# A change to a kernel

A Trainium2 kernel in raw Bass. Each change is traced through the code before it is run; then its result is given, and at the end why.

## The inputs

From the reference program:

~~~python
D_MODEL = 1024
BATCH = 1
SEQ = 256
DEPTH = 2
RMS_EPS = 1e-5
SSD_EXPAND = 2
SSD_INNER = SSD_EXPAND * D_MODEL
SSD_HEAD_DIM = 64
SSD_HEADS = SSD_INNER // SSD_HEAD_DIM
SSD_STATE = 128
SSD_GROUPS = 4
SSD_HPG = SSD_HEADS // SSD_GROUPS
SSD_CONV = 4
SSD_CHUNK = 128
SSD_CONV_CH = SSD_INNER + 2 * SSD_GROUPS * SSD_STATE
ATTN_HEAD_DIM = 128
ATTN_KV_HEADS = D_MODEL // ATTN_HEAD_DIM
ATTN_PATTERNS = ((128, 1), (512, 4), (2048, 16))
ATTN_N_PAT = len(ATTN_PATTERNS)
ATTN_Q_HEADS = ATTN_N_PAT * ATTN_KV_HEADS
ATTN_OUT = ATTN_KV_HEADS * ATTN_HEAD_DIM
ATTN_BLOCK = 128
ROPE_THETA = 500000.0
ROPE_DIM = ATTN_HEAD_DIM // 4
FFN_HIDDEN = -(-8 * D_MODEL // (3 * 256)) * 256
_SEGMENTS = (SSD_INNER, SSD_CONV_CH, SSD_HEADS, ATTN_Q_HEADS * ATTN_HEAD_DIM,
             ATTN_OUT, ATTN_OUT, D_MODEL, D_MODEL)
IN_SPLITS = tuple(int(s) for s in np.cumsum(_SEGMENTS)[:-1])
N_IN = int(sum(_SEGMENTS))
PLE_DIM = 256
MIX_WIDTH = D_MODEL
RET_HEAD_DIM = 128
def setup_inputs(seed=0):
    out = dict(first_inputs(seed))
    for name, value in second_inputs(seed + 1).items():
        if name != "x":
            out[name + "_2"] = value
    return out
def setup_inputs(seed=0):
    import zlib
    import numpy as np
    out = dict(_drawn_inputs(seed))
    spreads = {}
    factors = {'d_skip': 4.931,
     'ssd_norm': 2.779,
     'ret_norm_g_2': 5.82,
     'q_norm_g_2': 8.0,
     'k_norm_g_2': 8.0,
     'ple_norm_g_2': 4.488,
     'rel_bias_2': 6.977}
    for name, (base, spread) in spreads.items():
        noise = np.random.default_rng([zlib.crc32(name.encode()), seed]).standard_normal(out[name].shape)
        drawn = base * np.exp(spread * noise) if base else spread * noise
        out[name] = __import__('jax').numpy.asarray(drawn.astype(out[name].dtype))
    for name, factor in factors.items():
        out[name] = (out[name] * factor).astype(out[name].dtype)
    return out
~~~

## The kernel

This version passes the check below. Parts that the changes do not touch are left out, as marked.

~~~python
from contextlib import ExitStack
import numpy as np
import concourse.bass as bass
from concourse import mybir
F32 = mybir.dt.float32
F32R = mybir.dt.float32r
ALU = mybir.AluOpType
ACT = mybir.ActivationFunctionType
AX = mybir.AxisListType
P = 128
D = 1024
KD = D // P
S = 256
T = S // P
L = 2
INNER, GROUPS, STATE = 2048, 4, 128
HEADS = 32
HPG = HEADS // GROUPS
# ... lines 19 to 23 left out
NEG = -1e30
# ... lines 25 to 29 left out
RING = 3
# ... lines 31 to 43 left out
DOWN_AT = GU_AT + 2 * NGU
SINGLES = 4
DOWN_FULL = (KF - SINGLES) // 2
CHUNKS1 = DOWN_AT + DOWN_FULL + SINGLES
BLOCKS1 = DOWN_AT + KF // 2
assert CHUNKS1 % RING == 0
FULL_AT = DOWN_AT + SINGLES
PAIRED1 = (OUT_AT - 1, GU_AT - 1, CHUNKS1 - 1)
# ... lines 52 to 62 left out
BASE2 = L * CHUNKS1
C_MIX, C_FFN, C_CW, C_CB, C_SN = 0, 8, 16, 112, 136
C_DTB, C_AL, C_DS, C_WDT = 152, 184, 216, 248
N_PAR1 = C_WDT + KD * HEADS
# ... lines 67 to 73 stand in the diff
N_CONST1 = K_HEAD + HEADS
K_ROPE2 = 0
# ... lines 76 to 83 left out
        self.sem, self.base, self.n = sem, 0, 0
    def start(self, base):
        self.base, self.n = base, 0
    def then(self, eng, ins):
        ins.then_inc(self.sem, 1)
        self.n += 1
        eng.wait_ge(self.sem, self.base + self.n)
class Signal:
    def __init__(self, sem, per):
        self.sem, self.per = sem, per
    def at(self, layer, n):
        return layer * self.per + n
def bc(ap, *shape):
    return ap.to_broadcast([P, *shape])
def build(nc, stream, pars, const1, const2, onehot, relb, final_g, ple_g, w_x, out, rev):
    ctx = ExitStack()
    with ctx:
        def sb(name, shape, dt=F32):
            return ctx.enter_context(nc.sbuf_tensor(name, shape, dt))
        def sem(name):
            return ctx.enter_context(nc.semaphore(name))
        W = sb("w_raw", [P, RING, CH])
        WH = sb("w_high", [P, RING, CH], F32R)
        WL = sb("w_low", [P, RING, CH], F32R)
        h = sb("h", [P, T, D])
        uH = sb("u_high", [P, KD, S], F32R)
        uL = sb("u_low", [P, KD, S], F32R)
        b_at = nc.sbuf_base
        bH = sb("b_high", [P, 24, S], F32R)
        bL = sb("b_low", [P, 24, S], F32R)
        con_at = nc.sbuf_base
        con = sb("con", [P, N_CONST1])
        par = sb("par", [P, N_PAR])
# ... lines 117 to 124 stand in the diff
        adt_l = sb("adt_l", [P, T * HEADS], F32R)
        x_at = nc.sbuf_base
        X = sb("scratch", [P, 16384])
        ps = ctx.enter_context(nc.psum_tensor("ps", [P, 8, 512], F32))
# ... lines 129 to 134 stand in the diff
        head_of = con[:, K_HEAD:K_HEAD + HEADS]
        at = [0]
# ... lines 137 to 139 left out
            return X[:, start:start + n]
        def early(name, part, tile, n, dt=F32):
# ... lines 142 to 153 stand in the diff
        Y0 = cut(2048)
        Y = [Y0[:, i * 1024:(i + 1) * 1024].rearrange("p (t n) -> p t n", t=T) for i in range(2)]
        gate_a = Y0.rearrange("p (t n) -> p t n", t=T)
        btok = cut(512).rearrange("p (g n) -> p g n", g=GROUPS)
# ... lines 158 to 162 left out
        sg = Q0[:, 0:1024].rearrange("p (i t n) -> p i t n", i=2, t=T)
        ac = Q0[:, 1024:2048].rearrange("p (i t n) -> p i t n", i=2, t=T)
# ... lines 165 to 172 stand in the diff
        ev = [V0[:, i * 1024:(i + 1) * 1024].rearrange("p (t n) -> p t n", t=T) for i in range(2)]
        ev.append(Y[0])
# ... lines 175 to 181 left out
        cbm = M0.rearrange("p (t g l) -> p t g l", t=T, g=GROUPS)
# ... lines 183 to 185 left out
        at[0] = 0
# ... lines 187 to 191 left out
        kdec_c = con[:, K_KDEC:K_KDEC + 4]
# ... lines 193 to 212 left out
        msc = early("block_scores", 0, 4, 4 * (S + P))
        msc1 = msc[:, 0:4 * S].rearrange("p (h k) -> p h k", h=4)
        msc0 = msc[:, 4 * S:4 * (S + P)].rearrange("p (h k) -> p h k", h=4)
        mpT = early("block_probs_t", 0, 10, 4 * (S + P))
        mpT1 = mpT[:, 0:4 * S].rearrange("p (h k) -> p h k", h=4)
        mpT0 = mpT[:, 4 * S:4 * (S + P)].rearrange("p (h k) -> p h k", h=4)
        sg2 = early("embed_gate", 0, 16, T * D)[:, :].rearrange("p (t n) -> p t n", t=T)
        ple_gain = early("ple_gain", 1, 4, D)[:, :]
        dump = (rt[:, 0, :], rt[:, 1, :], rows2[:, 0, 0:512], rows2[:, 1, 512:1024])
        sq = early("squares", 1, 8, T * D)[:, :].rearrange("p (t n) -> p t n", t=T)
        assert max(used1, at[0]) <= 16384, (used1, at[0])
        sat = [0]
        def tiny(n):
            sat[0] += n
            return small[:, sat[0] - n:sat[0]]
        eps1, eps2 = tiny(1), tiny(1)
        ssum = tiny(T)
        rinv = tiny(T)
        squares4 = tiny(4)
        rinv_in = tiny(T)
        fix, scale2, rinv_g = tiny(T), tiny(T), tiny(T)
        gains = tiny(KD)
        rinv_ff = tiny(T)
        gsum = tiny(T)
        ginv = tiny(T)
        dt = tiny(T * HEADS)
        dtx, dta, dte, dtu, dtd, dtz, dtl = (tiny(T * HEADS) for _ in range(7))
        nega = tiny(HEADS)
        adt = tiny(T * HEADS)
        acum = tiny(3 * HEADS)
        nacum = tiny(T * HEADS)
        spare = tiny(8)
# ... lines 245 to 250 stand in the diff
        azi = tiny(T)
        head_ss = [tiny(T * 4) for _ in range(3)]
        head_mean = tiny(T * 4)
        mmax, mneg, mz = tiny(T * 4), tiny(T * 4), tiny(T * 4)
        ple_ss = tiny(T)
        assert sat[0] <= 1024
        w_loaded = [sem(f"w_loaded{i}") for i in range(RING)]
        high_ready = sem("high_ready")
        split_done = sem("split_done")
        products_done = sem("products_done")
        def signal(name, per):
            return Signal(sem(name), per)
# ... lines 263 to 268 left out
        cumt_ps = signal("cumt_ps", 1)
# ... lines 270 to 272 left out
        xt_ps = signal("xt_ps", GROUPS)
        row_ps = signal("row_ps", 2 * GROUPS)
        state_ps = signal("state_ps", GROUPS)
        yd_ps = signal("yd_ps", 2 * GROUPS)
        off_ps = signal("off_ps", GROUPS)
        yt_ps = signal("yt_ps", 2 * GROUPS)
# ... lines 279 to 300 left out
        cumt_out = signal("cumt_out", 1)
# ... lines 302 to 313 left out
        set_up = sem("set_up")
# ... lines 315 to 332 left out
        xdt_ready = signal("xdt_ready", GROUPS)
        ssd_m = signal("ssd_m", 2 * GROUPS)
        ssd_y = signal("ssd_y", 2 * GROUPS)
        y_scaled = signal("y_scaled", GROUPS)
        y_weighted = signal("y_weighted", 2 * GROUPS)
        conv_done = signal("conv_done", 6)
        y_ready = signal("y_ready", 2 * GROUPS)
        roped = signal("roped", 8)
        att_masked = signal("att_masked", 8)
        att_p = signal("att_p", 8)
        o_ready = signal("o_ready", 8)
# ... lines 344 to 350 stand in the diff
        ret_t_ps = signal("ret_t_ps", 2)
        rev_ps = sem("rev_ps")
# ... lines 353 to 414 left out
        def tok(t):
            return slice(t * P, (t + 1) * P)
        def four(ap):
            return ap.rearrange("p (j n) -> p j n", j=4)
# ... lines 419 to 421 left out
        def _(sp):
# ... lines 423 to 433 left out
            sp.dma_start(con[:, K_MASK:N_CONST1], const1[:, K_MASK:N_CONST1]).then_inc(masks_loaded, 16)
# ... lines 435 to 473 left out
        def _(pe):
# ... lines 475 to 478 left out
            def turn(o, i):
                return nc.tensor.transpose(o, i, ident)
# ... lines 481 to 495 left out
            def ffn_turn(l, q):
# ... lines 497 to 499 left out
                for j in range(4):
                    last = turn(ps[:, 4 + q, tok(j)], h[:, t, tok(4 * i + j)])
                last.then_inc(ffn_cols.sem, 1)
            def before(l, c):
                if c == 0:
                    start_turn(l, 2)
                if c == 2:
# ... lines 507 to 514 left out
                    for t in range(T):
                        last = nc.tensor.matmul(ps[:, 5, tok(t)], rinv_in[:, t:t + 1].to_broadcast([P, P]), ident,
                                                start=True, stop=True)
                    last.then_inc(rinv_ps.sem, 1)
                if c == 3:
                    pe.wait_ge(dtt_out.sem, dtt_out.at(l, 1))
                    pe.wait_ge(rinv_out.sem, rinv_out.at(l, 1))
                    for t in range(T):
                        last = nc.tensor.matmul(ps[:, 5, t * HEADS:(t + 1) * HEADS], dtT[0:HEADS, tok(t)],
                                                ident[0:HEADS, 0:HEADS], start=True, stop=True)
                    last.then_inc(dt_ps.sem, 1)
                if c == 6:
                    pe.wait_ge(ones_ready, 1)
                    pe.wait_ge(adt_ready.sem, adt_ready.at(l, 1))
                    for i, (m, t) in enumerate(((tri_r, 0), (tri_r, 1), (later_r, 0))):
                        o, a = ps[:, 5, i * HEADS:(i + 1) * HEADS], slice(t * HEADS, (t + 1) * HEADS)
                        nc.tensor.matmul(o, m[:, :], adt_h[:, a], start=True, stop=False)
                        last = nc.tensor.matmul(o, m[:, :], adt_l[:, a], start=False, stop=True)
# ... lines 533 to 539 stand in the diff
                    for g in range(GROUPS):
                        last = turn(ps[:, 4, tok(g)], BC[:, g, tok(0)])
                    last.then_inc(btok_ps.sem, 1)
                    for t in range(T):
                        for g in range(GROUPS):
# ... lines 545 to 547 left out
                for g, i in enumerate(XT):
                    if c == 2 * i + 5:
                        pe.wait_ge(conv_act.sem, conv_act.at(l, 3 + g))
                        if g == 0:
                            pe.wait_ge(btok_out.sem, btok_out.at(l, 1))
                            pe.wait_ge(cumt_out.sem, cumt_out.at(l, 1))
                        else:
                            pe.wait_ge(ssd_y.sem, ssd_y.at(l, 2 * g))
                        for t in range(T):
                            for j in range(4):
                                last = turn(ps[:, 4 + t, tok(j)], conv[:, j, tok(t)])
                        last.then_inc(xt_ps.sem, 1)
                    for t, at_c in ((0, 2 * i + 6), (1, 2 * i + 8)):
                        if c == at_c:
                            if t == 1:
                                pe.wait_ge(state_out.sem, state_out.at(l, g + 1))
                            elif g == 0:
                                pe.wait_ge(cb_masked.sem, cb_masked.at(l, 1))
# ... lines 566 to 578 stand in the diff
                        pe.wait_ge(ssd_exp.sem, ssd_exp.at(l, 2 * g + 1))
                        nc.tensor.matmul(ps[:, 6, :], btok[:, g, :], xds, start=True, stop=True).then_inc(state_ps.sem, 1)
                for g, i in enumerate(XT):
                    if c == 2 * i + 13:
                        pe.wait_ge(y_scaled.sem, y_scaled.at(l, g + 1))
                        if g < GROUPS - 1:
                            pe.wait_ge(xdt_ready.sem, xdt_ready.at(l, g + 2))
                        else:
                            pe.wait_ge(ssd_y.sem, ssd_y.at(l, 2 * GROUPS))
                        for t in range(T):
                            for j in range(4):
                                last = turn(ps[:, 4 + t, tok(j)], Y[g % 2][:, t, tok(j)])
                            last.then_inc(yt_ps.sem, 1)
                for g, i in enumerate(XT):
                    for t, at_c in ((0, 2 * i + 9), (1, 2 * i + 10)):
                        if c == at_c:
                            pe.wait_ge(ssd_m.sem, ssd_m.at(l, 2 * g + t + 1))
                            if g:
                                pe.wait_ge(y_weighted.sem, y_weighted.at(l, 2 * g))
                            for e in range(HPG):
                                last = nc.tensor.matmul(ps[:, 4 + t, e * HD:(e + 1) * HD], EM[t][:, e, :],
# ... lines 600 to 621 left out
                for n, s in enumerate(HEAD_AT):
                    hh = n % 4
                    if c == s:
                        pe.wait_ge(qk_out.sem, qk_out.at(l, 4 if n < 4 else 8))
                        if n == 0:
                            pe.wait_ge(y_weighted.sem, y_weighted.at(l, 2 * GROUPS))
# ... lines 628 to 637 left out
                for n, s in enumerate(HEAD_AT):
                    hh = n % 4
                    if c == s + 2:
# ... lines 641 to 645 left out
                        turn(ps[:, 7, tok(2)], sc1[:, tok(1)]).then_inc(pt_ps.sem, 1)
# ... lines 647 to 668 left out
            def by_rows(parts, banks, hi, lo, first, last_k, wait_for, between=None, t0_done=None):
# ... lines 670 to 681 left out
                last.then_inc(products_done, len(parts))
            def by_quarters(parts, banks, hi, lo, last_k, wait_for, quarter_done, turned):
                for q, (t, half) in enumerate(QUARTERS):
                    for slot, ks in parts:
# ... lines 686 to 691 left out
                        if q == 3:
                            last.then_inc(products_done, 1)
# ... lines 694 to 707 left out
            def chunk(l, c):
# ... lines 709 to 712 left out
                pe.wait_ge(split_done, l * CHUNKS1 + c + 1 + RING)
# ... lines 714 to 792 left out
                if c < SSD_AT or GU_AT <= c < DOWN_AT:
                    last.then_inc(products_done, 1)
# ... lines 795 to 898 left out
            def chunk2(l, c):
# ... lines 900 to 905 left out
                pe.wait_ge(split_done, BASE2 + n + 1 + RING)
                if c == PLE_AT:
                    pe.wait_ge(ple_split.sem, ple_split.at(l, 1))
                    for t in range(T):
# ... lines 910 to 915 left out
                        last.then_inc(*((ple_done.sem, 1) if t == 0 else (products_done, 1)))
                elif c < OUT2_AT:
# ... lines 918 to 935 left out
                    last.then_inc(products_done, 1)
# ... lines 937 to 963 left out
        def _(act):
            chain = scalar_chain
            def done(l, c, base=0):
                act.wait_ge(products_done, l * CHUNKS1 + c + 1 + RING)
            def split_high(l, c):
                n = D if DOWN_AT <= c < FULL_AT else CH
                act.wait_ge(w_loaded[c % RING], (l * (CHUNKS1 // RING) + c // RING + 1) * 16)
                act.wait_ge(products_done, l * CHUNKS1 + c + 1)
                nc.scalar.activation(WH[:, c % RING, 0:n], W[:, c % RING, 0:n], ACT.Copy).then_inc(high_ready, 1)
            def squared(q):
                t, i = QUARTERS[q]
                return nc.scalar.activation(rows[:, t, half_of(i)], h[:, t, half_of(i)], ACT.Square,
                                            accum_out=squares4[:, q:q + 1])
# ... lines 977 to 982 stand in the diff
            def ffn_to_high(l, q):
                act.wait_ge(ffn_weighted.sem, ffn_weighted.at(l, q + 1))
                high(q, colsF[:, q, :]).then_inc(ffn_high.sem, 1)
            act.dma_start(con[:, 0:K_MASK], const1[:, 0:K_MASK]).then_inc(late_loaded, 16)
            act.dma_start(par[:, :], pars[0:P, :]).then_inc(par_loaded, 16)
            act.wait_ge(set_up, 1)
            with act.Fori(0, L) as l:
                chain.start(l * SCH1)
                nc.scalar.activation(spare[:, 0:1], spare[:, 1:2], ACT.Copy)
# ... lines 992 to 1008 left out
                nc.scalar.activation(dtT[0:HEADS, :], ps[0:HEADS, 4, 0:S], ACT.Copy).then_inc(dtt_out.sem, 1)
                act.wait_ge(rinv_ps.sem, rinv_ps.at(l, 1))
                nc.scalar.activation(rinv_rows, ps[:, 5, 0:S], ACT.Copy).then_inc(rinv_out.sem, 1)
                for c in range(4, CHUNKS1):
                    split_high(l, c)
                    if c == 6:
# ... lines 1015 to 1017 left out
                        nc.scalar.activation(dte, dta, ACT.Exp, scale=-1.0).then_inc(dt_steps.sem, 1)
# ... lines 1019 to 1021 left out
                    if c == 9:
                        act.wait_ge(cum_out.sem, cum_out.at(l, 1))
                        nc.scalar.activation(dec_in, acum[:, HEADS:2 * HEADS], ACT.Exp)
                        nc.scalar.activation(dec_out, acum[:, 2 * HEADS:3 * HEADS], ACT.Exp).then_inc(decays.sem, 1)
# ... lines 1026 to 1042 left out
                    if c % 2 == 0 and 0 <= c // 2 - 2 < NT1 and TILES1[c // 2 - 2][0] not in "xBC":
# ... lines 1044 to 1053 left out
                        elif name[:2] == "gs":
                            if name == "gs0":
                                act.wait_ge(off_ps.sem, off_ps.at(l, GROUPS))
# ... lines 1057 to 1064 left out
                        else:
                            n = [q[0] for q in QK].index(name)
                            e = QK[n][2]
                            if n in (5, 6):
                                act.wait_ge(y_ready.sem, y_ready.at(l, 2 * GROUPS))
# ... lines 1070 to 1074 left out
                        for t in range(T):
                            ins = nc.scalar.activation(o[:, t, :], ps[:, 2 * (i % 2) + t, :], f, scale=rinv_in[:, t:t + 1])
# ... lines 1077 to 1083 stand in the diff
                    for n, at_c in enumerate(QK_OUT):
                        if c == at_c:
# ... lines 1086 to 1088 left out
                            nc.scalar.activation(o, ps[:, b:b + 2, :].rearrange("p b (j s) -> p (b j) s", j=2), ACT.Copy)\
                                .then_inc(qk_out.sem, 1)
                    for g, i in enumerate(XT):
                        if c == 2 * i + 8:
                            act.wait_ge(state_ps.sem, state_ps.at(l, g + 1))
                            if g:
                                act.wait_ge(off_ps.sem, off_ps.at(l, g))
                            nc.scalar.activation(state, ps[:, 6, :], ACT.Copy).then_inc(state_out.sem, 1)
# ... lines 1097 to 1107 stand in the diff
                            act.wait_ge(y_gated.sem, y_gated.at(l, g + 1))
                            for t in range(T):
                                ins = nc.scalar.activation(E0[:, t * 512:(t + 1) * 512], Y[g % 2][:, t, :], ACT.Square,
                                                           accum_out=gsum[:, t:t + 1])
                            chain.then(act, ins)
                            nc.scalar.activation(gsum, gsum, ACT.Sqrt, bias=eps1, scale=GROUPS / INNER).then_inc(group_root.sem, 1)
                        if c == 2 * i + 15:
                            for t in range(T):
                                act.wait_ge(y_weighted.sem, y_weighted.at(l, 2 * g + t + 1))
                                nc.scalar.activation(bH[:, 4 * g:4 * g + 4, tok(t)], four(ev[0][:, t, :]), ACT.Copy)\
                                    .then_inc(y_high.sem, 1)
                    for n, s in enumerate(HEAD_AT):
                        if c == s + 2:
                            act.wait_ge(att_masked.sem, att_masked.at(l, n + 1))
                            nc.scalar.activation(sc1, sc1, ACT.Exp, bias=anb[:, 1:2], scale=SCALE, accum_out=az[:, 1:2])
                            nc.scalar.activation(sc0, sc0, ACT.Exp, bias=anb[:, 0:1], scale=SCALE, accum_out=az[:, 0:1])\
                                .then_inc(att_exp.sem, 1)
                    for n, s in enumerate(HEAD_AT):
                        if c == s + 4:
# ... lines 1127 to 1129 left out
                            nc.scalar.activation(pT, ps[:, 7, 0:S + P], ACT.Copy).then_inc(pt_out.sem, 1)
                        if c == s + 5:
                            act.wait_ge(o_ps.sem, o_ps.at(l, n + 1))
                            nc.scalar.activation(bH[:, 16 + n, :], ps[:, 6, 0:S], ACT.Copy).then_inc(o_high.sem, 1)
# ... lines 1134 to 1152 left out
                    for j in range(NGU):
# ... lines 1154 to 1163 left out
                        if c == GU_AT + 2 * j + 6:
                            act.wait_ge(act_ps.sem, act_ps.at(l, j + 1))
                            nc.scalar.activation(bH[:, 2 * j:2 * j + 2, :], ps[:, 4 + j % 2, :].rearrange("p (i s) -> p i s", i=2),
                                                 ACT.Copy).then_inc(act_high.sem, 1)
                assert chain.n == SCH1, chain.n
            chain.start(L * SCH1)
            def split2_high(l, c):
                n = l * CHUNKS2 + c
                act.wait_ge(w_loaded[n % RING], ((BASE2 + n) // RING + 1) * 16)
                act.wait_ge(products_done, BASE2 + n + 1)
                nc.scalar.activation(WH[:, n % RING, :], W[:, n % RING, :], ACT.Copy).then_inc(high_ready, 1)
            def done2(l, c):
                act.wait_ge(products_done, l * CHUNKS2 + (BASE2 + c + 1 + RING))
# ... lines 1177 to 1229 left out
            for l in range(L):
# ... lines 1231 to 1247 left out
                for c in range(2, CHUNKS2):
# ... lines 1249 to 1254 left out
                    if c == 18:
                        act.wait_ge(mpt_ps.sem, mpt_ps.at(l, 1))
                        nc.scalar.activation(mpT0, four(ps[:, 5, :]), ACT.Copy)
                        nc.scalar.activation(mpT1, ps[:, 6:8, :].rearrange("p b (j s) -> p (b j) s", j=2), ACT.Copy).then_inc(mpt_out.sem, 1)
                        for t in range(T):
                            act.wait_ge(ret_weighted.sem, ret_weighted.at(l, t + 1))
                            nc.scalar.activation(uH[:, 0:4, tok(t)], four(cols2[:, 2 + t, :]), ACT.Copy).then_inc(merged_high.sem, 1)
# ... lines 1262 to 1294 left out
                    if c == 10:
                        act.wait_ge(kv_ps.sem, kv_ps.at(l, 1))
                        nc.scalar.activation(kvs, four(ps[:, 4, :]), ACT.Copy).then_inc(kv_out.sem, 1)
# ... lines 1298 to 1306 left out
                    if c == 16:
                        act.wait_ge(m_masked.sem, m_masked.at(l, 1))
                        for t, m in ((0, msc0), (1, msc1)):
                            for hh in range(4):
                                a = 4 * t + hh
                                ins = nc.scalar.activation(m[:, hh, :], m[:, hh, :], ACT.Exp, bias=mneg[:, a:a + 1],
                                                           accum_out=mz[:, a:a + 1])
                        ins.then_inc(m_exp.sem, 1)
                    if c == 20:
                        for t in range(T):
                            act.wait_ge(merged_cols.sem, merged_cols.at(L + l, T + t + 1))
                            nc.scalar.activation(uH[:, 4:8, tok(t)], four(ps[:, 4 + t, :]), ACT.Copy).then_inc(merged_high.sem, 1)
# ... lines 1319 to 1338 left out
            for q in range(4):
                gate_sigmoid(L - 1, q)
# ... lines 1341 to 1361 stand in the diff
            with pool.Fori(0, L) as l:
                pool.wait_ge(rotated.sem, rotated.at(l, 1))
                nc.gpsimd.tensor_tensor(out=by_head(kdec), in0=by_head(ev2[0][:, 0, :]), in1=bc(kdec_c.unsqueeze(2), 4, P),
# ... lines 1365 to 1368 left out
        def _(dve):
            chain = vector_chain
            def tt(o, a, b, op):
                return nc.vector.tensor_tensor(out=o, in0=a, in1=b, op=op)
            def split_low(l, c):
                n = D if DOWN_AT <= c < FULL_AT else CH
                dve.wait_ge(high_ready, l * CHUNKS1 + c + 1)
                tt(WL[:, c % RING, 0:n], W[:, c % RING, 0:n], WH[:, c % RING, 0:n].bitcast(F32), ALU.subtract).then_inc(split_done, 1)
# ... lines 1377 to 1379 left out
            def start_add(l, q):
# ... lines 1381 to 1384 left out
                else:
                    dve.wait_ge(products_done, l * CHUNKS1 + RING)
                nc.vector.scalar_tensor_tensor(out=h[:, t, half_of(i)], in0=quarter(q, (6, 7, 2, 3)), scalar=rinv_ff[:, t:t + 1],
                                               in1=h[:, t, half_of(i)], op0=ALU.mult, op1=ALU.add).then_inc(start_h.sem, 1)
            def weighted(q, src, col):
                i = QUARTERS[q][1]
                return tt(four(colsF[:, q, :]), four(src), bc(par[:, col + 4 * i:col + 4 * i + 4].unsqueeze(2), 4, P), ALU.mult)
            def low(q, src):
                t, i = QUARTERS[q]
                u = uH[:, 4 * i:4 * i + 4, tok(t)].bitcast(F32)
                return tt(uL[:, 4 * i:4 * i + 4, tok(t)], four(src), u, ALU.subtract)
# ... lines 1396 to 1401 left out
            def merge(l, q):
# ... lines 1403 to 1405 left out
                else:
                    dve.wait_ge(products_done, l * CHUNKS1 + OUT_AT + RING)
# ... lines 1408 to 1412 left out
            def ffn_add(l, q):
# ... lines 1414 to 1416 left out
                else:
                    dve.wait_ge(products_done, l * CHUNKS1 + GU_AT + RING)
# ... lines 1419 to 1425 left out
            def convolve(l, n, part):
# ... lines 1427 to 1429 left out
                if part == 0:
                    dve.wait_ge(products_done, l * CHUNKS1 + 2 * i + 2 + RING)
# ... lines 1432 to 1436 left out
                    tt(xpad[:, :, TAPS - 1:TAPS - 1 + S], ps[:, b:b + 2, :].rearrange("p b (j s) -> p (b j) s", j=2),
                       bc(rinv_rows.unsqueeze(1), 4, S), ALU.mult).then_inc(xbc_out.sem, 1)
# ... lines 1439 to 1449 left out
                    ins.then_inc(conv_done.sem, 1)
            nc.vector.memset(eps2, EPS2).then_inc(split_done, RING)
            nc.vector.memset(eps1, EPS1).then_inc(products_done, RING)
            nc.vector.memset(rinv_ff, 0.0)
            nc.vector.memset(spare, 0.0)
            nc.vector.memset(mneg, 0.0).then_inc(set_up, 1)
            nc.vector.memset(ps[:, 2:4, :], 0.0)
            nc.vector.memset(ps[:, 6:8, :], 0.0).then_inc(down_done.sem, 3)
            dve.wait_ge(down_done.sem, 3)
            with dve.Fori(0, L) as l:
# ... lines 1460 to 1478 left out
                tt(dtw_l[:, :], par[:, C_WDT:C_WDT + KD * HEADS], dtw_h[:, :].bitcast(F32), ALU.subtract).then_inc(dtw_ready.sem, 1)
# ... lines 1480 to 1484 left out
                def two(a):
                    return a.rearrange("p (t n) -> p t n", t=T)
                for c in range(4, CHUNKS1):
                    for g, i in enumerate(XT):
# ... lines 1489 to 1492 left out
                        if c == 2 * i + 12:
# ... lines 1494 to 1497 left out
                            chain.then(dve, tt(yoff.rearrange("p (e d) -> p e d", e=HPG), ps[:, 7, :].rearrange("p (e d) -> p e d", e=HPG),
                                               bc(dec_in[:, g * HPG:(g + 1) * HPG].unsqueeze(2), HPG, HD), ALU.mult))
                            tt(y[:, 1, :], y[:, 1, :], yoff, ALU.add).then_inc(ssd_y.sem, 1)
                    split_low(l, c)
                    if c == 5:
                        dve.wait_ge(dt_ps.sem, dt_ps.at(l, 1))
                        for t in range(T):
                            ins = nc.vector.scalar_tensor_tensor(out=two(dtx)[:, t, :], in0=ps[:, 5, t * HEADS:(t + 1) * HEADS],
# ... lines 1506 to 1517 left out
                    if c == 7:
# ... lines 1519 to 1523 left out
                        chain.then(dve, nc.vector.scalar_tensor_tensor(out=two(adt), in0=two(dt), scalar=-1.0,
                                                                       in1=bc(nega.unsqueeze(1), T, HEADS), op0=ALU.mult, op1=ALU.mult))
                        chain.then(dve, nc.vector.tensor_copy(adt_h[:, :], adt))
                        tt(adt_l[:, :], adt, adt_h[:, :].bitcast(F32), ALU.subtract).then_inc(adt_ready.sem, 1)
                    if c == 9:
# ... lines 1529 to 1536 stand in the diff
                        for t in range(T):
                            ins = tt(cbm[:, t], four(ps[:, 6 + t, :]), bc(tri_r[:, :].bitcast(F32).unsqueeze(1), GROUPS, P), ALU.mult)
# ... lines 1539 to 1541 left out
                    for g, i in enumerate(XT):
                        hs = slice(g * HPG, (g + 1) * HPG)
                        y = Y[g % 2]
                        def heads(a):
                            return a.rearrange("p (e d) -> p e d", e=HPG)
                        if c == 2 * i + 7:
# ... lines 1548 to 1550 left out
                            for t in range(T):
                                tt(heads(y[:, t, :]), heads(ps[:, 4 + t, :]),
                                   bc(par[:, C_DS + g * HPG:C_DS + (g + 1) * HPG].unsqueeze(2), HPG, HD), ALU.mult)
                                ins = tt(heads(xdt[:, t, :]), heads(ps[:, 4 + t, :]),
                                         bc(dt[:, t * HEADS + g * HPG:t * HEADS + (g + 1) * HPG].unsqueeze(2), HPG, HD), ALU.mult)
# ... lines 1556 to 1558 left out
                            tt(heads(xds), heads(ps[:, 4, :]), bc(dt_out[:, g * HPG:(g + 1) * HPG].unsqueeze(2), HPG, HD), ALU.mult)\
                                .then_inc(xds_ready.sem, 1)
# ... lines 1561 to 1567 stand in the diff
                            tt(y, y, ev[0], ALU.mult).then_inc(y_gated.sem, 1)
                        if c == 2 * i + 13:
# ... lines 1570 to 1574 left out
                        if c == 2 * i + 15:
                            for t in range(T):
                                dve.wait_ge(yt_ps.sem, yt_ps.at(l, 2 * g + t + 1))
                                tt(four(ev[0][:, t, :]), four(ps[:, 4 + t, :]),
                                   bc(par[:, C_SN + 4 * g:C_SN + 4 * g + 4].unsqueeze(2), 4, P), ALU.mult).then_inc(y_weighted.sem, 1)
                            for t in range(T):
                                dve.wait_ge(y_high.sem, y_high.at(l, 2 * g + t + 1))
                                tt(bL[:, 4 * g:4 * g + 4, tok(t)], four(ev[0][:, t, :]), bH[:, 4 * g:4 * g + 4, tok(t)].bitcast(F32),
                                   ALU.subtract).then_inc(y_ready.sem, 1)
# ... lines 1584 to 1586 left out
                    for n, (name, i, e, _) in enumerate(QK):
                        if c == 2 * i + 5:
# ... lines 1589 to 1591 left out
                            for t in range(T):
                                xx = for_h[:, t]
                                tt(rope_a[:, t], xx[:, :, 0:32], bc(rope_c[:, t, :].unsqueeze(1), 4, 32), ALU.mult)
                                tt(rope_b[:, t, :, 0:half], xx[:, :, half:32], bc(rope_s[:, t, 0:half].unsqueeze(1), 4, half), ALU.mult)
                                ins = tt(rope_b[:, t, :, half:32], xx[:, :, 0:half], bc(rope_s[:, t, half:32].unsqueeze(1), 4, half), ALU.mult)
# ... lines 1597 to 1610 left out
                    for n, s in enumerate(HEAD_AT):
                        if c == s + 2:
                            dve.wait_ge(set_up, 1)
# ... lines 1614 to 1623 left out
                        if c == s + 5:
                            dve.wait_ge(o_high.sem, o_high.at(l, n + 1))
                            tt(bL[:, 16 + n, :], ps[:, 6, 0:S], bH[:, 16 + n, :].bitcast(F32), ALU.subtract).then_inc(o_ready.sem, 1)
                    if c == ATT_AT + 1:
                        for t in range(T):
                            if t == 0:
                                dve.wait_ge(t0_done.sem, t0_done.at(l, 1))
                            else:
                                dve.wait_ge(products_done, l * CHUNKS1 + ATT_AT + RING)
# ... lines 1633 to 1663 left out
                    for j in range(NGU):
# ... lines 1665 to 1670 left out
                        if c == GU_AT + 2 * j + 6:
                            dve.wait_ge(act_high.sem, act_high.at(l, j + 1))
                            tt(bL[:, 2 * j:2 * j + 2, :], ps[:, 4 + j % 2, :].rearrange("p (i s) -> p i s", i=2),
                               bH[:, 2 * j:2 * j + 2, :].bitcast(F32), ALU.subtract).then_inc(act_ready.sem, 1)
# ... lines 1675 to 1680 left out
            def split2_low(l, c):
                n = l * CHUNKS2 + c
                dve.wait_ge(high_ready, BASE2 + n + 1)
                tt(WL[:, n % RING, :], W[:, n % RING, :], WH[:, n % RING, :].bitcast(F32), ALU.subtract).then_inc(split_done, 1)
# ... lines 1685 to 1703 left out
            def out2_add(l, q):
# ... lines 1705 to 1707 left out
                else:
                    dve.wait_ge(products_done, l * CHUNKS2 + (BASE2 + GATE_AT + RING))
# ... lines 1710 to 1723 left out
            for l in range(L):
# ... lines 1725 to 1740 left out
                for c in range(2, CHUNKS2):
                    if c == 16:
                        dve.wait_ge(bias_loaded, 16)
                        dve.wait_ge(set_up, 1)
# ... lines 1745 to 1791 left out
                    if c == 3:
                        pt = par[:, C_PT:C_PT + 2 * S].rearrange("p (k s) -> p k s", k=2)
                        chain.then(dve, nc.vector.tensor_copy(bH[:, 0:2, :], pt))
                        tt(bL[:, 0:2, :], pt, bH[:, 0:2, :].bitcast(F32), ALU.subtract).then_inc(ple_split.sem, 1)
# ... lines 1796 to 1839 left out
                    if c == 15:
# ... lines 1841 to 1843 left out
                        tt(heads8(rt), heads8(ps[:, 4:6, :]), bc(by_head(head_mean).unsqueeze(3), T, 4, P), ALU.add).then_inc(centred.sem, 1)
# ... lines 1845 to 1847 left out
                    if c == 20:
                        for t in range(T):
                            dve.wait_ge(merged_high.sem, merged_high.at(L + l, T + t + 1))
                            tt(uL[:, 4:8, tok(t)], four(ps[:, 4 + t, :]), uH[:, 4:8, tok(t)].bitcast(F32), ALU.subtract)\
# ... lines 1852 to 1876 left out
def constants():
    i = np.arange(P)
    c1 = np.zeros((P, N_CONST1), np.float32)
# ... lines 1880 to 1885 stand in the diff
        ok = (dist >= 0) & (dist % dil == 0) & (dist // dil <= window // dil)
        c1[:, K_MASK + g * S:K_MASK + (g + 1) * S] = np.where(ok, 0.0, NEG)
# ... lines 1888 to 1895 left out
    c1[:, K_ROPE1:K_KDEC] = np.concatenate(table(500000.0, 32), 1)
# ... lines 1897 to 1900 left out
    for k in range(4):
        c2[:, K_DECAY + k * P:K_DECAY + (k + 1) * P] = np.where(rel >= 0, np.exp(log_g[k] * np.maximum(rel, 0)) * SCALE, 0)
        c2[:, K_QPOW + k * P:K_QPOW + (k + 1) * P] = np.exp(log_g[k] * (i + 1.0))[None, :]
        c1[:, K_KDEC + k] = np.exp(log_g[k] * (P - 1 - i)) * SCALE
# ... lines 1905 to 1910 left out
    for j in range(REV):
        onehot[bucket[S - 1 - j] if j < S else BUCKETS, j] = 1.0 if j < S else NEG
    return c1, c2, onehot
# ... lines 1914 to 1923 left out
def lay_out(a):
# ... lines 1925 to 1956 left out
    c1, c2, onehot = constants()
# ... lines 1958 to 1977 left out
~~~

## The check

Each version is built for the chip and then run in the instruction-level simulator with its race detector on. The run must end, and the outputs must be finite and agree with the reference within bounds. A version can fail by a data race, a semaphore race, a deadlock, NaN or inf, wrong values, a read of memory that it has not written, or a refusal by the build. The simulator fills memory that was never written with NaN and refuses most reads of bytes that still belong to an earlier tile.

## Change 1, to the kernel above

~~~diff
--- before.py
+++ after.py
@@ -67,7 +67,7 @@
 C_NG, C_YW, C_QN, C_KN, C_FG, C_PT = 0, 8, 16, 17, 18, 26
 N_PAR2 = C_PT + 2 * S
 N_PAR = max(N_PAR1, N_PAR2)
-K_ID, K_TRI, K_LATER, K_MASK = 0, 128, 256, 384
+K_ID, K_TRI, K_LATER, K_STEPS, K_MASK = 0, 128, 256, 384, 512
 K_ROPE1 = K_MASK + NPAT * S
 K_KDEC = K_ROPE1 + 2 * T * 32
 K_HEAD = K_KDEC + 4
@@ -117,8 +117,7 @@
         small = sb("small", [P, 1024])
         tri_r = nc.alloc_sbuf_tensor_at("tri_r", [P, P], F32R, offset=con_at + K_TRI * 4)
         later_r = nc.alloc_sbuf_tensor_at("later_r", [P, P], F32R, offset=con_at + K_LATER * 4)
-        ident_r = sb("ident_r", [P, P], F32R)
-        never_r = sb("never_r", [P, P], F32R)
+        steps_r = nc.alloc_sbuf_tensor_at("steps_r", [P, P], F32R, offset=con_at + K_STEPS * 4)
         dtw_h = sb("dtw_h", [P, KD * HEADS], F32R)
         dtw_l = sb("dtw_l", [P, KD * HEADS], F32R)
         adt_h = sb("adt_h", [P, T * HEADS], F32R)
@@ -129,6 +128,7 @@
         ident = con[:, K_ID:K_ID + P]
         tri = con[:, K_TRI:K_TRI + P]
         later = con[:, K_LATER:K_LATER + P]
+        steps = con[:, K_STEPS:K_STEPS + P]
         mask = con[:, K_MASK:K_MASK + NPAT * S].rearrange("p (g k) -> p g k", g=NPAT)
         rope_c = con[:, K_ROPE1:K_ROPE1 + T * 32].rearrange("p (t j) -> p t j", t=T)
         rope_s = con[:, K_ROPE1 + T * 32:K_ROPE1 + 2 * T * 32].rearrange("p (t j) -> p t j", t=T)
@@ -142,12 +142,12 @@
             at_byte = b_at + (part * 24 + tile) * S * 4
             return nc.alloc_sbuf_tensor_at(name, [P, n], dt, offset=at_byte)
         xpad = early("xpad", 0, 8, 4 * (S + TAPS))[:, :].rearrange("p (j s) -> p j s", j=4)
-        rinv_rows = early("rinv_rows", 1, 8, S)[:, :]
+        rinv_rows = early("rinv_rows", 0, 13, S)[:, :]
         xdt = early("xdt", 0, 16, T * 512)[:, :].rearrange("p (t n) -> p t n", t=T)
         conv = early("conv", 0, 20, 4 * S)[:, :].rearrange("p (j s) -> p j s", j=4)
         EM = [early(f"ssd_decay{i}", 1, 16 + 4 * i, HPG * P)[:, :].rearrange("p (e l) -> p e l", e=HPG)
               for i in range(2)]
-        DR = early("decay_rows", 1, 12, HPG * P, F32R)
+        DR = [early(f"decay_rows{t}", 1, 8 + 4 * t, HPG * P, F32R) for t in range(T)]
         BC0 = cut(2048)
         BC = BC0.rearrange("p (j s) -> p j s", j=8)
         gate_s = BC0.rearrange("p (t n) -> p t n", t=T)
@@ -165,8 +165,8 @@
         E_AT = at[0]
         E0 = cut(1536)
         dtT = E0[:, 1024:1280]
-        cumT = E0[:, 1024:1024 + P]
-        cum_hl = nc.alloc_sbuf_tensor_at("cum_high_low", [P, T, 2 * HEADS], F32R, offset=x_at + (E_AT + 1280) * 4)
+        cumT = nc.alloc_sbuf_tensor_at("cum_rows", [P, P], F32R, offset=x_at + (E_AT + 1024) * 4)
+        cum_hl = nc.alloc_sbuf_tensor_at("cum_high_low", [P, T, GROUPS, 2, HPG], F32R, offset=x_at + (E_AT + 1280) * 4)
         sc1, sc0 = E0[:, 0:768], E0[:, 768:1152]
         pT = E0[:, 1152:1536]
         V0 = cut(2048)
@@ -245,6 +245,7 @@
         dec_in = tiny(HEADS)
         dec_out = tiny(HEADS)
         dt_out = tiny(HEADS)
+        never = tiny(1)
         amax = tiny(T)
         anb = tiny(T)
         az = tiny(T)
@@ -344,7 +345,8 @@
         ssd_gated = signal("ssd_gated", T)
         act_ready = signal("act_ready", NGU)
         act_rows = signal("act_rows", NGU)
-        decay_rows = signal("decay_rows", GROUPS)
+        rows_masked = signal("rows_masked", 1)
+        rows_loaded = [signal(f"rows_loaded{t}", 16 * GROUPS) for t in range(T)]
         xds_ready = signal("xds_ready", GROUPS)
         y_gated = signal("y_gated", GROUPS)
         ple_done = signal("ple_done", 1)
@@ -533,7 +535,7 @@
                     last.then_inc(cum_ps.sem, 1)
                 if c == 8:
                     pe.wait_ge(cum_out.sem, cum_out.at(l, 1))
-                    turn(ps[:, 5, 0:P], cum_hl[:, :, :].rearrange("p t n -> p (t n)").bitcast(F32)).then_inc(cumt_ps.sem, 1)
+                    turn(ps[:, 5, 0:P], cum_hl[:, :, :, :, :].rearrange("p t g k e -> p (t g k e)").bitcast(F32)).then_inc(cumt_ps.sem, 1)
                 if c == 8:
                     pe.wait_ge(conv_act.sem, conv_act.at(l, 2))
                     pe.wait_ge(dt_given.sem, dt_given.at(l, 1))
@@ -566,13 +568,10 @@
                             else:
                                 pe.wait_ge(ssd_y.sem, ssd_y.at(l, 2 * g))
                                 pe.wait_ge(qk_out.sem, qk_out.at(l, g))
-                            pe.wait_ge(decay_rows.sem, decay_rows.at(l, g + 1))
-                            one_col = (tri_r, later_r)[t][:, P // 2 - 1:P // 2].to_broadcast([P, P])
+                            pe.wait_ge(rows_loaded[t].sem, rows_loaded[t].at(l, 16 * (g + 1)))
                             for b in range(2):
-                                nc.tensor.matmul(four(ps[:, 6 + b, :]), ident_r[:, :], bc(never_r[:, :].unsqueeze(1), 4, P),
-                                                 start=True, stop=False)
-                                last = nc.tensor.matmul(ps[:, 6 + b, :], one_col, DR[:, b * 512:(b + 1) * 512],
-                                                        start=False, stop=True)
+                                last = nc.tensor.matmul(ps[:, 6 + b, :], steps_r[:, :], DR[t][:, b * 512:(b + 1) * 512],
+                                                        start=True, stop=True)
                             last.then_inc(row_ps.sem, 1)
                     if c == 2 * i + 7:
                         pe.wait_ge(xds_ready.sem, xds_ready.at(l, g + 1))
@@ -977,6 +976,9 @@
             def high(q, src):
                 t, i = QUARTERS[q]
                 return nc.scalar.activation(uH[:, 4 * i:4 * i + 4, tok(t)], four(src), ACT.Copy)
+            def load_rows(g, t):
+                n = t * 2 * HEADS + g * 2 * HPG
+                act.dma_start(DR[t][0:2, :].bitcast(F32), cumT[n:n + 2 * HPG, :].bitcast(F32)).then_inc(rows_loaded[t].sem, 16)
             def start_to_high(l, q):
                 act.wait_ge(start_weighted.sem, start_weighted.at(l, q + 1))
                 high(q, colsF[:, q, :]).then_inc(start_high.sem, 1)
@@ -1077,7 +1079,11 @@
                         ins.then_inc(tile_out.sem, 1)
                     if c == 10:
                         act.wait_ge(cumt_ps.sem, cumt_ps.at(l, 1))
-                        nc.scalar.activation(cumT, ps[:, 5, 0:P], ACT.Copy).then_inc(cumt_out.sem, 1)
+                        nc.scalar.activation(cumT[:, :], ps[:, 5, 0:P], ACT.Copy).then_inc(cumt_out.sem, 1)
+                        act.wait_ge(rows_masked.sem, rows_masked.at(l, 1))
+                        act.wait_ge(cumt_out.sem, cumt_out.at(l, 1))
+                        load_rows(0, 0)
+                        load_rows(0, 1)
                     if c == 10:
                         act.wait_ge(btok_ps.sem, btok_ps.at(l, 1))
                         nc.scalar.activation(btok, four(ps[:, 4, :]), ACT.Copy).then_inc(btok_out.sem, 1)
@@ -1097,11 +1103,13 @@
                         for t, at_c in ((0, 2 * i + 7), (1, 2 * i + 9)):
                             if c == at_c:
                                 act.wait_ge(row_ps.sem, row_ps.at(l, 2 * g + t + 1))
+                                if g < GROUPS - 1:
+                                    load_rows(g + 1, t)
                                 if g:
                                     act.wait_ge(yd_ps.sem, yd_ps.at(l, 2 * (g - 1) + t + 1))
                                 for e in range(HPG):
                                     a = t * HEADS + g * HPG + e
-                                    ins = nc.scalar.activation(EM[t][:, e, :], ps[:, 6 + e // 4, tok(e % 4)], ACT.Exp,
+                                    ins = nc.scalar.activation(EM[t][:, e, 1:P], four(ps[:, 6 + e // 4, :])[:, e % 4, 1:P], ACT.Exp,
                                                                bias=nacum[:, a:a + 1])
                                 ins.then_inc(ssd_exp.sem, 1)
                         if c == 2 * i + 13:
@@ -1341,21 +1349,18 @@
         @block.gpsimd
         def _(pool):
             pool.wait_ge(late_loaded, 16)
-            nc.gpsimd.tensor_copy(ident_r[:, :], ident)
-            nc.gpsimd.tensor_scalar(never_r[:, :], later, NEG, None, ALU.mult)
+            nc.gpsimd.tensor_copy(steps_r[:, :], steps)
+            nc.gpsimd.memset(never, NEG)
             nc.gpsimd.tensor_copy(tri_r[:, :], tri)
             nc.gpsimd.tensor_copy(later_r[:, :], later).then_inc(ones_ready, 1)
             pool.wait_ge(masks_loaded, 16)
             with pool.Fori(0, L) as l:
-                def rows_of(g):
-                    pool.wait_ge(cumt_out.sem, cumt_out.at(l, 1))
-                    if g:
-                        pool.wait_ge(row_ps.sem, row_ps.at(l, 2 * g))
-                    nc.gpsimd.tensor_tensor(out=DR[:, :].rearrange("p (e l) -> p e l", e=HPG), in0=bc(cumT.unsqueeze(1), HPG, P),
-                                            in1=bc(head_of[:, g * HPG:(g + 1) * HPG].unsqueeze(2), HPG, P),
-                                            op=ALU.mult).then_inc(decay_rows.sem, 1)
-                for g in range(GROUPS):
-                    rows_of(g)
+                pool.wait_ge(products_done, l * CHUNKS1 + RING)
+                for t in range(T):
+                    ins = nc.gpsimd.tensor_tensor(out=DR[t][:, :].rearrange("p (e l) -> p e l", e=HPG),
+                                                  in0=bc(con[:, K_ID + 1:K_ID + 1 + P].unsqueeze(1), HPG, P),
+                                                  in1=bc(never.unsqueeze(2), HPG, P), op=ALU.mult)
+                ins.then_inc(rows_masked.sem, 1)
             def by_head(a):
                 return a.rearrange("p (h n) -> p h n", h=4)
             pool.wait_ge(tables_loaded, 16)
@@ -1529,8 +1534,9 @@
                         dve.wait_ge(cum_ps.sem, cum_ps.at(l, 1))
                         nc.vector.tensor_scalar(nacum, ps[:, 5, 0:T * HEADS], -1.0, None, ALU.mult)
                         nc.vector.tensor_copy(acum, ps[:, 5, 0:3 * HEADS])
-                        chain.then(dve, nc.vector.tensor_copy(cum_hl[:, :, 0:HEADS], two(ps[:, 5, 0:T * HEADS])))
-                        tt(cum_hl[:, :, HEADS:2 * HEADS], two(ps[:, 5, 0:T * HEADS]), cum_hl[:, :, 0:HEADS].bitcast(F32), ALU.subtract)\
+                        cums = ps[:, 5, 0:T * HEADS].rearrange("p (t g e) -> p t g e", t=T, g=GROUPS)
+                        chain.then(dve, nc.vector.tensor_copy(cum_hl[:, :, :, 0, :], cums))
+                        tt(cum_hl[:, :, :, 1, :], cums, cum_hl[:, :, :, 0, :].bitcast(F32), ALU.subtract)\
                             .then_inc(cum_out.sem, 1)
                     if c == 10:
                         dve.wait_ge(cb_ps.sem, cb_ps.at(l, 1))
@@ -1561,7 +1567,9 @@
                         for t, at_c in ((0, 2 * i + 8), (1, 2 * i + 10)):
                             if c == at_c:
                                 dve.wait_ge(ssd_exp.sem, ssd_exp.at(l, 2 * g + t + 1))
-                                tt(EM[t], EM[t], bc(cbm[:, t, g, :].unsqueeze(1), HPG, P), ALU.mult).then_inc(ssd_m.sem, 1)
+                                nc.vector.tensor_copy(EM[t][:, :, 0:1], bc(cbm[:, t, g, 0:1].unsqueeze(1), HPG, 1))
+                                tt(EM[t][:, :, 1:P], EM[t][:, :, 1:P], bc(cbm[:, t, g, 1:P].unsqueeze(1), HPG, P - 1), ALU.mult)\
+                                    .then_inc(ssd_m.sem, 1)
                         if c == 2 * i + 12:
                             dve.wait_ge(ssd_y.sem, ssd_y.at(l, 2 * g + 2))
                             dve.wait_ge(tile_out.sem, tile_out.at(l, ACT_TILE[ZT[g]]))
@@ -1880,6 +1888,7 @@
     c1[:, K_ID:K_ID + P] = np.eye(P)
     c1[:, K_TRI:K_TRI + P] = i[:, None] <= i[None, :]
     c1[:, K_LATER:K_LATER + P] = i[:, None] > i[None, :]
+    c1[:, K_STEPS:K_STEPS + P] = (i[:, None] <= i[None, :]) | (i[:, None] == 1)
     c1[:, K_HEAD:K_HEAD + HEADS] = i[:, None] % HEADS == np.arange(HEADS)[None, :]
     dist = (P + i)[:, None] - np.arange(S)[None, :]
     for g, (window, dil) in enumerate(PATTERNS):
~~~

### Trace

1. Hunks in order.
- Constants: `K_STEPS` at 384, `K_MASK` moves to 512.
- `ident_r` and `never_r` go; `steps_r` lies over the `con` columns.
- A `steps` view is added.
- `rinv_rows` moves from part 1 tile 8 to part 0 tile 13. `DR` becomes two buffers, part 1 tiles 8-11 and 12-15.
- `cumT` becomes an F32R tensor at E0 column 1024; `cum_hl` is reordered to (t, g, k, e).
- `never` takes one column of `small`.
- `rows_masked` and `rows_loaded[t]` replace `decay_rows`.
- PE: the transpose view changes, and one matmul per bank replaces two (banks 6, 7).
- ACT: `load_rows` DMAs are added; Exp covers columns 1..127 only.
- Pool: `DR` is filled once a layer.
- DVE: `cum_hl` is written in the new order; column 0 of `EM` is written separately.
- Host: the steps table.

2. Is the algebra right? `steps[k,m]` is 1 for k<=m or k=1. Rows 0 and 1 of `DR[t]` hold high and low, and both reach every m. Row k>=2 holds NEG where `con[k, 1+l]` is 1, which is l=k-1. So `out[m,l]` is cum[l] plus NEG for 1<=l<=m-1. For m=5 the masked columns are 1..4. For m=127 they are 1..126, and for m=0 none. Column 0 cannot be masked, because row 1 carries low. Column l=127 reads `con` column 128, which is tri column 0: it is 1 only in row 0, and the load replaces row 0. In rows 2 and up it gives zero.

3. What happens to column 0? ACT skips it, and DVE writes `EM[t][:, :, 0:1]` from `cbm[..., 0:1]`. `cbm` is already multiplied by `tri_r`, so only m=0 is nonzero there, where the decay is exp(0)=1. The two DVE writes do not overlap, and the second carries `ssd_m`. The values agree with the old form.

4. Does the load take the right rows? Transposing `(t g k e)` puts t*64+g*16+k*8+e on partitions. `n = t * 2 * HEADS + g * 2 * HPG` gives 0 for (0,0), 16 for g=1, and 112 for t=1, g=3. Sixteen rows of 128 make 2048 elements. The destination is 2 rows of 1024, so k=0 lands in row 0 and k=1 in row 1, ordered by e. The two sides have different shapes. The Trainium skill's DMA page picks the engine count as a divisor of both sides' slowest dimensions, so differing dimensions are usable; here it is 2. Both sides are bitcast to F32, so no cast is asked of an ACT queue. The values were rounded when `cum_hl` was written as F32R.

5. Semaphore counts: `rows_loaded[t]` has 64 per layer. PE waits l*64+16(g+1): 16, 32, 48, 64, then 80 in layer 1. The load of g+1 follows ACT's wait on `row_ps` 2g+t+1, and that PE work itself waited for load g. Only one load per semaphore is therefore in flight, and partial counts cannot mix. The same `row_ps` wait frees `DR[t]` before it is overwritten. ACT waits on `cumt_out` before the first loads, so its own copy has landed.

6. Could a later write hit `cumT` during a load? The squares use E0 columns 0..1023. `sc0` and `pT` overlap columns 1024-1151, but attention follows `y_weighted` 2*GROUPS, which comes through PE work that waited for the last loads. That closes.

7. Pool at layer start: `products_done >= l * CHUNKS1 + RING`. In layer 0 the eps1 memset supplies 3. In layer 1 it needs every chunk of layer 0, so PE has read the old bL tiles 8-15. `rows_masked` then precedes the first loads. All 128 rows of `DR` are written before the matmul reads them, and nothing in this path waits on a later chunk.

8. Pool to Pool: `memset(never, NEG)` is later read by `in1=bc(never...)`, and tri column 0, rewritten by the `tri_r` copy, is read through `con[:, K_ID+1...]`. Neither `masks_loaded` nor layer 0's `products_done` proves that those Pool writes completed. Is that a race? The Trainium skill's GPSIMD page says core k runs instruction N+1 after finishing its own share of N, and requires a wait when a *different* core wrote the partitions. Both operands here are read on the partitions that wrote them, so each core follows its own writes. Other instructions also lie between. DVE does wait on its own memsets (`down_done`), so a detector that ignored core ownership could object. This is a residual risk.

9. `DR[0]` now shares tiles 8-11 with `bL[:, 8:12]`, which group 2 writes at DVE c=2*XT[2]+15 after `yt_ps` (PE c=2*XT[2]+13). Group 3 reads `DR[0]` at PE c=2*XT[3]+6. With a spacing of 2 or 3 tiles that is +10 or +12, before the turn at +13, so PE order and `yt_ps` close it. With a spacing of 4 it is +14 and is not closed.
XT is in a left-out line. The PE wait on `y_weighted` at 2i+9 for work at 2i_prev+15 needs at least 2, since DVE runs at most about two chunks ahead there. The xt turn preceding the previous group's yt turn allows up to 4. One x, one z and one qk tile per group (the `qk_out` wait at g, the single `ev[0]`) suggests 3, though no printed line fixes it. `DR[1]` with group 3 reads at +8 against a write at +15, which closes.

10. `rinv_rows` at part 0 tile 13: `xpad` from tile 8 takes four tiles plus a few bytes and ends within tile 12; `xdt` starts at 16. bH tiles 12-15 are written by group 3 at 2*XT[3]+15 after `y_weighted`, which DVE issues after its convolutions. The layer-start write follows `rinv_ps`, after PE's old bH reads. It closes on the printed lines; buffers in left-out lines are not visible.

11. Operands: `steps_r` is covered by the `con[:, 0:K_MASK]` load and by `ones_ready`, for which PE waits at c=6. `cum_hl` patterns merge t and g into a constant step of 16. Pool touches only SBUF. Two 512 B tensors go and `con` grows 512 B, so space shrinks.

12. Weighing: no certain fault was found. The riskiest access is group 3's load and read of `DR[0]` beside the group 2 write of `bL[:, 8:12]`, closed by DVE's `yt_ps` wait if the spacing is at most three. Next is Pool's unwaited read of `never`. The forecast is a pass, with a data race as the likeliest alternative.

Verdict before the run: it passes the check (chance of passing: 64 in 100).

### Result

The version read memory that it had not written, or went out of bounds.

~~~text
RuntimeError: Attempt to read data for sbuf tensor con (id: 14) accessed memory that's potentially conflicting with
  - tri_r_49 (line 118, 
~~~

## Why change 1 failed

Another version passed the same check. Against the failing version:

~~~diff
--- before.py
+++ after.py
@@ -67,7 +67,7 @@
 C_NG, C_YW, C_QN, C_KN, C_FG, C_PT = 0, 8, 16, 17, 18, 26
 N_PAR2 = C_PT + 2 * S
 N_PAR = max(N_PAR1, N_PAR2)
-K_ID, K_TRI, K_LATER, K_STEPS, K_MASK = 0, 128, 256, 384, 512
+K_TRI, K_LATER, K_STEPS, K_ID, K_MASK = 0, 128, 256, 384, 520
 K_ROPE1 = K_MASK + NPAT * S
 K_KDEC = K_ROPE1 + 2 * T * 32
 K_HEAD = K_KDEC + 4
@@ -1350,12 +1350,12 @@
         def _(pool):
             pool.wait_ge(late_loaded, 16)
             nc.gpsimd.tensor_copy(steps_r[:, :], steps)
-            nc.gpsimd.memset(never, NEG)
             nc.gpsimd.tensor_copy(tri_r[:, :], tri)
             nc.gpsimd.tensor_copy(later_r[:, :], later).then_inc(ones_ready, 1)
             pool.wait_ge(masks_loaded, 16)
             with pool.Fori(0, L) as l:
                 pool.wait_ge(products_done, l * CHUNKS1 + RING)
+                pool.wait_ge(set_up, 1)
                 for t in range(T):
                     ins = nc.gpsimd.tensor_tensor(out=DR[t][:, :].rearrange("p (e l) -> p e l", e=HPG),
                                                   in0=bc(con[:, K_ID + 1:K_ID + 1 + P].unsqueeze(1), HPG, P),
@@ -1457,6 +1457,7 @@
             nc.vector.memset(eps1, EPS1).then_inc(products_done, RING)
             nc.vector.memset(rinv_ff, 0.0)
             nc.vector.memset(spare, 0.0)
+            nc.vector.memset(never, NEG)
             nc.vector.memset(mneg, 0.0).then_inc(set_up, 1)
             nc.vector.memset(ps[:, 2:4, :], 0.0)
             nc.vector.memset(ps[:, 6:8, :], 0.0).then_inc(down_done.sem, 3)
~~~

The message names a read of `con` that conflicts with `tri_r`. The pair is printed; the reading instruction is not, but the only read of `con` that the change adds over the columns of `tri_r` is the Pool fill of `DR[t]`. Its input is `con[:, K_ID + 1:K_ID + 1 + P]`. With `K_ID = 0` that is columns 1 to 128, and column 128 is `K_TRI`, the first column of `tri_r`, which lies at `con_at + K_TRI * 4`. Pool has just written those bytes as `tri_r` through `nc.gpsimd.tensor_copy(tri_r[:, :], tri)`, so reading them as `con` is refused. The deciding rule comes from the check's description and the message: most reads of bytes must go through the tensor that owns them.

The repair sets `K_TRI, K_LATER, K_STEPS, K_ID, K_MASK = 0, 128, 256, 384, 520`. The slice becomes columns 385 to 512. The aliases cover 0 to 383, and column 512 is a zero from `np.zeros`, loaded with `con[:, 0:K_MASK]`. This removes the overlap rather than silencing the check. Moving the `never` memset to DVE and waiting on `set_up` does not bear on the message.

The code shows only the checker objecting: column 128 is 1 in row 0 and 0 elsewhere, before and after the copy, and the load replaces rows 0 and 1.

The trace in hindsight. Step 2 computed the overrun, "l=127 reads `con` column 128, which is tri column 0", and judged only its value. Step 8 met it again ("tri column 0, rewritten by the `tri_r` copy, is read through `con[:, K_ID+1...]`") and asked only about order between Q7 cores. It was assumed that settled order and a harmless value make the read acceptable. The line `tri_r = nc.alloc_sbuf_tensor_at(..., offset=con_at + K_TRI * 4)` and the stated refusal of reads of bytes under another owner would have shown it. The kernel before the change had no such read: `never_r` read `later` before `later_r` was written, and `ident` ends at column 127.

Step 6 also errs: `pT` starts at E0 column 1152, so of these two only `sc0` overlaps `cumT`.

Of the secondary risks, the passing version orders `never` through `set_up`; whether that was needed is not run. The `DR[0]` and `bL[:, 8:12]` sharing is not altered by the hunks shown, and that version passed.

To carry over. When a change shifts a slice of a tensor by one past its own block, check whether the last column lies under an alias placed over that tensor and already written. A harmless value and a settled order do not answer a checker that tracks which tensor owns the bytes.
